# A change to a kernel

A Trainium2 kernel in raw Bass. Each change is traced through the code before it is run; then its result is given, and at the end why.

## The inputs

From the reference program:

~~~python
D_MODEL = 1024
BATCH = 1
SEQ = 512
DEPTH = 2
N_A = DEPTH // 2
N_B = DEPTH - N_A
PLE_DIM = 256
N_HEADS = 16
HEAD_DIM = 64
ROPE_DIM = 32
QK_DIM = HEAD_DIM + ROPE_DIM
Q_LORA = 384
KV_LORA = 256
MIX_WIDTH = N_HEADS * HEAD_DIM
MLA_IN = Q_LORA + KV_LORA + ROPE_DIM + MIX_WIDTH
SB_IN = 2 * MIX_WIDTH
ROPE_THETA = 10000.0
Q_BLOCK = 128
EPS = 1e-6
N_A_LAYERS = DEPTH // 2
N_B_LAYERS = DEPTH - N_A_LAYERS
CHUNK = 128
A_EXPAND = 2
A_WIDTH = A_EXPAND * D_MODEL
A_GROUPS = 16
A_GROUP_DIM = A_WIDTH // A_GROUPS
N_Q_HEADS = D_MODEL // HEAD_DIM
N_KV_HEADS = max(1, N_Q_HEADS // 8)
Q_PER_KV = N_Q_HEADS // N_KV_HEADS
B_WIDTH = N_Q_HEADS * HEAD_DIM
KV_WIDTH = N_KV_HEADS * HEAD_DIM
WINDOW = 128
EPS_2 = 1e-5
_drawn_inputs = setup_inputs
def setup_inputs(seed=0):
    out = dict(first_inputs(seed))
    for name, value in second_inputs(seed + 1).items():
        if name != "x":
            out[name + "_2"] = value
    return out
def setup_inputs(seed=0):
    import zlib
    import numpy as np
    out = dict(_drawn_inputs(seed))
    spreads = {}
    factors = {'mla_ln_g': 8.0,
     'mla_q_norm_g': 8.0,
     'mla_kv_norm_g': 8.0,
     'mla_q_head_g': 8.0,
     'mla_k_head_g': 8.0,
     'kv_ln_g': 8.0,
     'sb_ln_g': 8.0,
     'a_norm_g_2': 8.0,
     'a_ln_g_2': 31.36,
     'a_ln_b_2': 28.855,
     'a_bs_2': 8.0,
     'kv_norm_g_2': 23.258,
     'b_kv_2': 19.404,
     'b_norm_g_2': 21.512,
     'b_bq_2': 8.0,
     'b_sinks_2': 182.264,
     'final_norm_g_2': 20.359}
    for name, (base, spread) in spreads.items():
        noise = np.random.default_rng([zlib.crc32(name.encode()), seed]).standard_normal(out[name].shape)
        drawn = base * np.exp(spread * noise) if base else spread * noise
        out[name] = __import__('jax').numpy.asarray(drawn.astype(out[name].dtype))
    for name, factor in factors.items():
        out[name] = (out[name] * factor).astype(out[name].dtype)
    return out
~~~

## The kernel

This version passes the check below. Parts that the changes do not touch are left out, as marked.

~~~python
import numpy as np
from contextlib import ExitStack
import concourse.bass as bass
from concourse import mybir
F32 = mybir.dt.float32
F32R = mybir.dt.float32r
I32 = mybir.dt.int32
ALU = mybir.AluOpType
ACT = mybir.ActivationFunctionType
AX = mybir.AxisListType
P = 128
T = 512
MB = T // P
D = 1024
KD = D // P
HEADS = 16
# ... lines 17 to 26 left out
NG = 96
# ... lines 28 to 61 left out
class Linear:
    def __init__(self, name, w, kt, groups, token_major, acts, items, by_tile=False):
        self.name, self.w, self.kt, self.groups, self.token_major, self.by_tile = name, w, kt, groups, token_major, by_tile
        self.acts, self.items = acts, items
        self.n = len(groups)
        self.lpg = groups[0][1] // P if by_tile else (kt + 1) // 2
class Chain:
    def __init__(self, eng, sem):
        self.eng, self.sem, self.n, self.off = eng, sem, 0, 0
    def mark(self, ins):
        ins.then_inc(self.sem, 1)
        self.n += 1
        return self.n
    def wait(self, n):
        self.eng.wait_ge(self.sem, n + self.off)
# ... lines 77 to 87 left out
def build(nc, ctx, ins, out, cols):
    sems = {}
    def S(name):
        if name not in sems:
            sems[name] = ctx.enter_context(nc.semaphore(name))
        return sems[name]
# ... lines 94 to 107 left out
    xT = keep("xT", [P, KD, T])
    stage = [keep(f"stage{s}", [P, 2, T]) for s in range(4)]
    SG = at[0]
    sg = keep("sg", [P, KD, T])
    tmp = [keep(f"tmp{s}", [P, T]) for s in range(2)]
    SGM = at[0]
    sgm = [keep(f"sgm{s}", [P, T]) for s in range(2)]
    sq = [keep(f"sq{s}", [P, T]) for s in range(2)]
    acc = keep("acc", [P, T])
    rstd = keep("rstd", [P, T])
    ncst = cols["inv_mla"][1]
    cst = keep("cst", [P, ncst])
    ident, keep_t, inv_mla = (cst[:, slice(*cols[n])] for n in ("ident", "keep_t", "inv_mla"))
# ... lines 121 to 126 left out
    ones = keep("ones", [P, P])
    gains_row = keep("gains_row", [NG, P])
    gains = keep("gains", [P, NG])
# ... lines 130 to 134 left out
    def put(name, shape, kb, dt=F32, of=None):
        off = (R2 if of is None else of) + int(kb * 1024)
        assert of is not None or off + int(np.prod(shape[1:])) * 4 <= R2 + R2_SIZE, name
        return nc.alloc_sbuf_tensor_at(name, shape, dt, offset=off)
# ... lines 139 to 211 left out
    bq_t = put("bq_t", [P, MB, P], 8, of=SGM)
    q_hi = [[put(f"q_hi{b}{s}", [P, T], 64 + 4 * b + 2 * s, F32R) for s in range(2)] for b in range(2)]
    q_lo = [put(f"q_lo{b}", [P, T], 72 + 2 * b, F32R) for b in range(2)]
    pw = [put(f"pw{s}", [P, MB, 256], 16 + 4 * s) for s in range(2)]
    pwT = [put(f"pwT{s}", [P, MB, 256], 24 + 4 * s) for s in range(2)]
# ... lines 217 to 223 stand in the diff
        v = small[:, sm[0]:sm[0] + n]
        sm[0] += n
        if len(shape) == 2:
            v = v.rearrange("p (a b) -> p a b", b=shape[1])
        if len(shape) == 3:
            v = v.rearrange("p (a b c) -> p a b c", b=shape[1], c=shape[2])
        return v
    lat_ss = little(2 * MB)
    kr_ss = little(MB, 1)
    q_ss, k_ss = little(HEADS, MB), little(HEADS, MB)
    mx, nb, ssum, rsum, esink = little(MB), little(MB), little(MB), little(MB), little(MB)
    nb_w, ssum_w, es_w = ([little(MB) for _ in range(2)] for _ in range(3))
    neg_sink = little(HEADS)
    mx_w = [little(MB) for _ in range(2)]
    bn_st = little(MB, 4, 6)
    bn_mv = little(MB, 2)
# ... lines 240 to 245 stand in the diff
    sin_t = keep("sin_t", [P, MB, 16])
    cos_t = keep("cos_t", [P, MB, 16])
# ... lines 248 to 255 left out
    OB = [(o_bh[:, k, :], o_bl[:, k, :]) for k in range(KD)]
    first_item, n_items = {}, 0
    for name, n in (("p0", 2), ("h_mla", 8), ("latent", 5), ("o_mla", 8), ("x0", 8), ("h_kv", 8), ("h_sb", 8), ("o_sb", 8),
                    ("p1", 2), ("x1", 8), ("h_g", 8), ("y", 16), ("h_bq", 8), ("h_bkv", 8), ("o_b", 8)):
        first_item[name] = n_items
        n_items += n
    def items(name, a=0, b=99):
        return [first_item[name] + k for k in range(a, b)]
# ... lines 264 to 270 left out
    def columns(a, b, step=T):
        return [(c, min(step, b - c)) for c in range(a, b, step)]
# ... lines 273 to 275 left out
    LINEARS = [
# ... lines 277 to 283 left out
        Linear("out0", ins["mla_w_out"][0], 8, columns(T, D), False, OM, items("o_mla")),
        Linear("gate0", ins["ple_w_gate"][0], 8, columns(0, D), False, A1, items("x0")),
        Linear("sh_k", w_sh, 8, columns(0, D), False, A0, items("h_kv")),
        Linear("sh_v", w_sh, 8, columns(D, 2 * D), True, A0, items("h_kv")),
        Linear("sb_gate", w_sb, 8, columns(D, 2 * D), False, A1, items("h_sb")),
        Linear("sb_q", w_sb, 8, columns(0, T), False, A1, items("h_sb")),
        Linear("sb_q2", w_sb, 8, columns(T, D), False, A1, items("h_sb"), by_tile=True),
        Linear("out1", ins["sb_w_out"][0], 8, columns(0, D), False, A0, items("o_sb")),
        Linear("proj1", ins["ple_w_proj"][1], 2, columns(0, D), False, PT_, items("p1")),
        Linear("gate1", ins["ple_w_gate"][1], 8, columns(0, D), False, A1, items("x1")),
        Linear("g_v", w_g, 8, columns(GW, 2 * GW), True, A0, items("h_g")),
        Linear("g_u", w_g, 8, columns(0, GW), False, A0, items("h_g")),
        Linear("g_g", w_g, 8, columns(2 * GW, 3 * GW), False, A0, items("h_g")),
        Linear("g_out", ins["a_w_out_2"][0], 16, columns(0, D), False, Y, items("y")),
        Linear("b_q0", w_b, 8, columns(0, T), True, A0, items("h_bq")),
# ... lines 299 to 305 stand in the diff
               "g_out": ("x_new", 24), "b_out": ("x_new", 32),
               "gate1": ("g_read", 0), "g_v": ("g_read", 8), "g_u": ("g_read", 24), "g_g": ("g_read", 40)}
    bank_free = {"mla_gate0": [("mla_cq_read", 4), ("src_ready", source(first_item["latent"] + 4))], "mla_gate1": [("mla_gate1_read", 7)] * 2}
    group_read = []
    for L in LINEARS:
        lin[L.name] = L
        L.load0, L.group0 = len(loads), n_groups
        L.read, L.read0 = read_by.get(L.name, (L.name + "_read", 0))
        for g, (c0, w) in enumerate(L.groups):
            group_read.append((L.read, L.read0 + 4 * (g + 1)))
            if L.by_tile:
                for c in range(c0, c0 + w, P):
                    loads.append((L, 0, L.kt, c, P))
# ... lines 319 to 328 left out
        if L.name in bank_free:
# ... lines 330 to 332 left out
    def result_bank(m, half):
        return ps[4 * ((lin["b_out"].group0 + half) % 2) + m]
# ... lines 335 to 347 left out
    def gain(name, k=0, rows=P):
        c = GAIN[name] + k
        return gains[0:rows, c:c + 1]
# ... lines 351 to 358 left out
    def _(sp_):
        sp_.dma_start(cst[:, :], ins["consts"][:, 0:ncst]).then_inc(S("cst_in"), 16)
        sp_.dma_start(p_tok[:, :, :], ins["p"][0, 0].rearrange("(m p) c -> p m c", p=P)).then_inc(S("p0_in"), 16)
        def load(r, i=None):
# ... lines 363 to 365 left out
            if r >= 4:
                sp_.wait_ge(S("lo_ready"), turn + (r - 3))
            src = src[:, :, c0:c0 + w] if i is None else src[:, :, bass.ds(i * (2 * T) + c0, w)]
            sp_.dma_start(slab(stage[r % 4], L, nk, w), src).then_inc(loaded[r % 4], 16)
        for r in range(end_load("proj0")):
            load(r)
        for m in range(MB):
            sp_.dma_start(x_tok[:, m, :], ins["x"][0, m * P:(m + 1) * P, :]).then_inc(S(f"x_in{m}"), 16)
        for L in LINEARS[1:]:
            if L.name in LOOPED:
                with sp_.Fori(0, L.n // 2) as i:
                    for r in range(L.load0, L.load0 + 2 * L.lpg):
                        load(r, i)
            else:
                for r in range(L.load0, end_load(L.name)):
# ... lines 381 to 397 stand in the diff
                pe.wait_ge(S("o2_read"), HEADS)
                pe.wait_ge(S("src_ready"), source(first_item["p1"] + 1))
            if G == 1:
                pe.wait_ge(S("x_new"), 4)
            if G == lin["out1"].group0 + 1:
                pe.wait_ge(S("ws_ok"), 4)
            if G == lin["b_out"].group0 + 1:
                pe.wait_ge(S("ow_read"), HEADS)
            if G in (lin["g_g"].group0, lin["g_g"].group0 + 1):
                pe.wait_ge(S("sv_read"), GROUPS + (4 if G % 2 == 0 else 8))
            if G == lin["g_v"].group0 + 2:
                pe.wait_ge(S("ws_bias"), 4)
            if G in norm_bank:
                pe.wait_ge(S("rstd_ok"), norm_bank[G])
            banks = ps[4 * (G % 2):4 * (G % 2) + 4]
            if G >= 2:
                pe.wait_ge(S(group_read[G - 2][0]), group_read[G - 2][1] + (0 if i is None else 8 * i))
            w = L.groups[g][1]
            def products(k, n):
                r = L.load0 + g * L.lpg + k // 2
# ... lines 418 to 424 stand in the diff
                if k % 2 == 0:
                    pe.wait_ge(S("lo_ready"), (r + 1) + (0 if i is None else 2 * L.lpg * i))
                pe.wait_ge(S("act_lo"), L.items[k] + 1)
                if k in before:
                    before[k]()
                if r == len(loads) - 1:
                    if k == L.kt - 1:
                        for n in range(4):
                            products(k - 1, n)
                            products(k, n).then_inc(S("bank_done"), 1)
                    continue
                for n in range(4):
                    if L.name == "mla_cq" and g == k == 0:
                        pe.wait_ge(S("x_new"), 4 + n + 1)
# ... lines 439 to 445 left out
        def linear(name, r=None, before={}, late={}, second={}):
            L = lin[name]
            if name in LOOPED:
                with pe.Fori(0, L.n // 2) as i:
                    for g in range(2):
                        group(L, g, i)
            else:
                for g in range(L.n):
                    group(L, g, before={**({**before, **({} if r is None else norm(r, L.group0))} if g == 0 else {}), **(second if g == 1 else {}),
                                           **(late if g == L.n - 1 else {})})
        norm_bank = {lin[name].group0 + 1: r + 1 for r, name in enumerate(("mla_cq", "sh_k", "g_v", "b_q0"))}
        def token_sums(r, bank, c):
            pe.wait_ge(S("acc_done"), 7 * (r + 1))
            for m in range(MB):
                t = pe.matmul(bank[:, c + m:c + m + 1], acc[:, m * P:(m + 1) * P], ones[:, 0:1], start=True, stop=True)
            t.then_inc(S("norm_done"), 1)
        def norm(r, G):
            bank = ps[4 * ((G + 1) % 2) + 3]
            def sums():
                pe.wait_ge(S(group_read[G - 1][0]), group_read[G - 1][1])
                token_sums(r, bank, 0)
            def spread():
                pe.wait_ge(S("diag_ok"), r + 1)
                pe.matmul(bank[:, :], ones[:, :], sq[0][:, :], start=True, stop=True).then_inc(S("rstd_done"), 1)
# ... lines 470 to 474 left out
        pe.transpose(ps[7][:, NG:NG + MB], pos_f[:, :], ident[0:MB, 0:MB]).then_inc(S("gains_T"), 1)
# ... lines 476 to 508 left out
        def mla_gate_tile(L, j, bank, a, b):
# ... lines 510 to 514 left out
            wh, wl = slab(w_hi[r % 2], L, KD, P), slab(w_lo[r % 2], L, KD, P)
# ... lines 516 to 524 left out
        def to_T(s, ring, sem, bank=6):
            for m in range(MB):
                t = pe.transpose(ps[bank][0:QK, m * P:(m + 1) * P], ring[s][:, m, :], ident)
            t.then_inc(S(sem), 1)
# ... lines 529 to 572 left out
        def out_rows(l, a, b, tiles, last):
# ... lines 574 to 577 left out
            wh, wl = slab(w_hi[r % 2], L, nk, w), slab(w_lo[r % 2], L, nk, w)
            for n in tiles:
                at = n * P - c0
                for k in range(a, b):
                    pe.wait_ge(S("act_lo"), L.items[k] + 1)
                    sl = slice(at, at + P)
# ... lines 584 to 586 left out
        def mla_step(h, s, i):
            first, last = h == 0, h == HEADS - 1
# ... lines 589 to 591 left out
            if first:
                pe.wait_ge(S(group_read[G + 3][0]), group_read[G + 3][1])
# ... lines 594 to 610 left out
        G = lin["kv_up"].group0
# ... lines 612 to 690 left out
        G = lin["sb_q"].group0
        assert G % 2 == 0
        def q_tile(j, a, b):
            L = lin["sb_q2"]
            r = L.load0 + j
            if a == 0:
                pe.wait_ge(S("lo_ready"), r + 1)
                if j < 2:
                    pe.wait_ge(S(group_read[G - 1][0]), group_read[G - 1][1])
                else:
                    pe.wait_ge(S("sb_q2_read"), j - 1)
            wh, wl = slab(w_hi[r % 2], L, KD, P), slab(w_lo[r % 2], L, KD, P)
# ... lines 703 to 738 left out
        def ws_sums():
            G = lin["g_v"].group0
            pe.wait_ge(S("ws_ok"), 4)
            pe.wait_ge(S(group_read[G][0]), group_read[G][1])
# ... lines 743 to 763 left out
        G = lin["b_q1"].group0
        assert G % 2 == 0
        def keys_and_q():
            pe.wait_ge(S(group_read[G - 1][0]), group_read[G - 1][1])
# ... lines 768 to 797 left out
        def win_values(h, s, e, first=False):
            pe.wait_ge(S("pwT_ok"), h + 1)
            if h >= HEADS - 3:
                pe.wait_ge(S("pwT_end"), h - (HEADS - 4))
            if not first:
                pe.wait_ge(S("ow_read"), h)
            for j in range(MB):
                n = min(256, T - j * P)
                t = pe.matmul(ps[W_OUT][:, j * P:j * P + n], v_dup[:, e, j, :], pwT[s][:, j, 0:n],
                              start=j == 0, stop=j == MB - 1, skip_group_check=True)
            t.then_inc(S("ow_done"), 1)
        def win_q(i, bank=W_Q):
# ... lines 810 to 815 left out
        def gate_tile(j, a, b):
# ... lines 817 to 824 left out
            wh, wl = slab(w_hi[r % 2], L, KD, P), slab(w_lo[r % 2], L, KD, P)
            for k in range(a, b):
                mm = three(ps[W_Q][:, :], wh[:, k, :], wl[:, k, :], *L.acts[k], k == 0, k == KD - 1)
            if b == KD:
                mm.then_inc(S("ring_used"), 1)
        def win_step(h):
            i, s = h // 2, h % 2
            gate = i + 1 < PAIRS
            if h + 2 < HEADS:
                pe.wait_ge(S("wexp_done"), h + 1)
                win_scores(h + 2, s, (h + 2) // 8)
            if s == 0 and i + 2 < PAIRS:
# ... lines 837 to 842 stand in the diff
                pe.wait_ge(S("b_q1_read"), 4)
                pe.wait_ge(S("kv_dup"), 2)
                pe.wait_ge(S("bq_hi"), 2)
# ... lines 846 to 855 left out
        pe.wait_ge(S("b_q1_read"), 2)
        win_q(1, W_PROBS)
        gate_tile(0, 0, KD)
# ... lines 859 to 881 stand in the diff
        ahead = [0]
        def split_to(r, i=None):
            while ahead[0] <= r:
# ... lines 885 to 895 left out
        def hi(s):
            src, h, _ = parts(s)
            name, k = item(s)
            if name in ROUND:
                act.wait_ge(S("x_new"), 8 * ROUND[name] + k + 1)
                act.activation(h, xT[:, k, :], ACT.Identity, scale=gain(name, k)).then_inc(S("act_hi"), 1)
# ... lines 902 to 906 left out
        def group_done(L, g, i=None):
            act.wait_ge(S("ring_used"), L.load0 + (g + 1) * L.lpg + (0 if i is None else i * 2 * L.lpg))
        def linear(name, read=None, extra=(), first=None, further=False, near=False):
            L, extra = lin[name], list(extra)
            def reads(g, banks, i=None):
                if read:
                    if L.load0 + (g + 1) * L.lpg < len(loads):
                        group_done(L, g, i)
                    for n in banks:
                        read(L, g if i is None else g + 2 * i, n, ps[4 * ((L.group0 + g) % 2) + n])
            def groups(count, i=None):
                for g in range(count):
                    for j in range(L.lpg):
                        split_to(L.load0 + g * L.lpg + j + 1, i)
                        if g and j < 2:
                            reads(g - 1, range(4) if L.lpg == 1 else range(2 * j, 2 * j + 2), i)
                        if extra:
                            extra.pop(0)()
                end = L.load0 + count * L.lpg
                split_to(end + (0 if near else 1), i)
                if first:
                    first()
                reads(count - 1, range(2), i)
                if further:
                    split_to(end + 2, i)
                reads(count - 1, range(2, 4), i)
            if name in LOOPED:
                n = 3 if further else 1 if near else 2
                split_to(L.load0 + n - 1)
                assert ahead[0] == L.load0 + n
                with act.Fori(0, L.n // 2) as i:
                    ahead[0] = L.load0 + n
                    groups(2, i)
                ahead[0] = end_load(name) + n
            else:
                groups(L.n)
            assert not extra
        def square(r, k):
            act.wait_ge(S("x_new"), 8 * r + k + 1)
            if k >= 2 or r:
                act.wait_ge(S("acc_done"), 7 * r + (max(1, k - 2) if k >= 2 else 0))
            act.activation(sq[k % 2][:, :], xT[:, k, :], ACT.Square).then_inc(S("sq_done"), 1)
        def chunk(t, k):
            return t[:, k, :] if isinstance(k, int) else t[:, bass.ds(k, 1), :]
        def silu_gate(L, g, n, bank):
            k = 4 * g + n
            act.wait_ge(S(L.read), k + 1)
            act.activation(sg[:, k, :], sg[:, k, :], ACT.Silu).then_inc(S("sg_ready"), 1)
# ... lines 955 to 958 left out
        def normed_rows(t, r):
            def read(L, g, n, bank):
                if g == 0 and n == 0:
                    act.wait_ge(S("nrm_ok"), r + 1)
                act.activation(t[:, n, g * T:(g + 1) * T], bank[:, :], ACT.Identity, scale=nrm[:, n:n + 1]).then_inc(S(L.read), 1)
# ... lines 964 to 966 left out
        act.dma_start(gains_row[:, :], ins["gains"]).then_inc(S("rows_in"), 16)
# ... lines 968 to 991 left out
        def the_masks():
# ... lines 993 to 998 left out
            act.activation(ident_r[:, :], ident, ACT.Copy).then_inc(S("masks_ok"), 1)
# ... lines 1000 to 1007 left out
        def latent_squares(rows):
            for m in rows:
                for (a, b), to in (((0, Q_LORA), lat_ss[:, m:m + 1]), ((Q_LORA, Q_LORA + KV_LORA), lat_ss[:, MB + m:MB + m + 1]),
                                   ((Q_LORA + KV_LORA, 672), kr_ss[:, m, :])):
                    last = act.activation(lat_sq[:, m, a:b], proj[:, m, a:b], ACT.Square, accum_out=to)
            last.then_inc(S("lat_sq"), 1)
# ... lines 1014 to 1024 left out
        def squares(src, n, step):
            if step:
                act.wait_ge(S("tok_red"), step)
            act.activation(sq_tok[:, :, 0:n].rearrange("p m (h d) -> p m h d", h=4), src, ACT.Square).then_inc(S("tok_sq"), 1)
# ... lines 1029 to 1035 left out
        def kv_read(L, g, n, bank):
            act.activation(kv_tok[:, 2 * g:2 * g + 2, n, :], bank[:, :].rearrange("p (a c) -> p a c", a=2), ACT.Identity,
                           scale=lat_ss[:, MB + n:MB + n + 1]).then_inc(S(L.read), 1)
# ... lines 1039 to 1050 left out
        def head_T(h, s, sem, to, g, ok, bank=6):
            act.wait_ge(S(sem), h + 1)
            if not (isinstance(h, int) and h < 2):
                act.wait_ge(S("s_done"), MB * (h - 1))
            act.activation(to[s][0:QK, :], ps[bank][0:QK, :], ACT.Identity, scale=gain(g, 0, QK)).then_inc(S(ok), 1)
# ... lines 1056 to 1059 left out
        def probs(h, s, between=None):
            if h:
                act.wait_ge(S("pT_done"), h)
            for r, j in enumerate(reversed(range(MB))):
# ... lines 1064 to 1068 left out
                scale = q_ss[:, h, j:j + 1] if isinstance(h, int) else q_ss[:, bass.ds(h, 1), j]
                act.activation(pr[:, QRY_COL[j]:QRY_COL[j] + n], ps[b][:, c:c + n], ACT.Exp, bias=nb[:, j:j + 1],
                               scale=scale, accum_out=ssum[:, j:j + 1]).then_inc(S("exp_done"), 1)
# ... lines 1072 to 1077 left out
        def o_hi(pair, buf, sem, name, t=tmp[0]):
# ... lines 1079 to 1131 left out
        def sigmoid(l, r, after):
            def read(L, g, n, bank):
                k = 4 * g + n
                if k >= 2:
                    act.wait_ge(S("x_new"), 8 * r + k - 1)
# ... lines 1137 to 1165 left out
        def soft(h, s, first=False):
# ... lines 1167 to 1175 left out
            for p, (_, a, b) in enumerate(PIECES):
                link.wait(done[p])
                done[p] = link.mark(act.activation(z[:, a:b], z[:, a:b], ACT.Exp, scale=-1.0))
            for p, (_, a, b) in enumerate(PIECES):
                link.wait(done[p])
# ... lines 1181 to 1240 left out
        def v_read(L, g, n, bank):
            if g == 0 and n == 0:
                act.wait_ge(S("nrm_ok"), 3)
            act.activation(v_g[:, 4 * g:4 * g + 4, n, :], bank[:, :].rearrange("p (g d) -> p g d", g=4), ACT.Identity,
                           scale=nrm[:, n:n + 1]).then_inc(S(L.read), 1)
# ... lines 1246 to 1270 left out
        def x_square(r, after=None):
            def read(L, g, n, bank):
                k = 4 * g + n
# ... lines 1274 to 1281 stand in the diff
            def do():
                hi_two(name, t)()
                hi_two(name, t + 1)()
# ... lines 1285 to 1287 left out
        def win_q(i, bank=W_Q):
# ... lines 1289 to 1291 left out
            act.activation(q_hi[i % 2][0][:, :], ps[bank][:, :], ACT.Copy, scale=HD ** -0.5).then_inc(S("bq_hi"), 1)
        def win_probs(h, s, between=None):
# ... lines 1294 to 1296 left out
            for n in range(MB):
# ... lines 1298 to 1301 left out
                act.activation(pw[s][:, n, a:256], ps[W_SCORES[s] + n // 2][:, c + a:c + 256], ACT.Exp, bias=nb_w[s][:, n:n + 1],
                               accum_out=ssum_w[s][:, n:n + 1])
            act.activation(es_w[s], nb_w[s], ACT.Exp, bias=sink[:, h:h + 1]).then_inc(S("wexp_done"), 1)
# ... lines 1305 to 1314 left out
        def gate_tanh(j):
# ... lines 1316 to 1318 left out
            act.activation(sgm[j % 2][:, :], sg[:, j, :], ACT.Tanh).then_inc(S("tanh_ok"), 1)
        def win_pair(i):
# ... lines 1321 to 1324 left out
            if i > 0:
                o_hi(i - 1, o_bh, "ow_read", "o_b", tmp[(i - 1) % 2])
# ... lines 1327 to 1337 left out
        win_q(1, bank=W_PROBS)
        win_probs(0, 0)
        split_to(lin["b_gate"].load0 + 1)
# ... lines 1341 to 1353 stand in the diff
        ahead = [0]
        def split_to(r, i=None):
            while ahead[0] <= r:
# ... lines 1357 to 1365 left out
        def lo(s):
# ... lines 1367 to 1369 left out
            if name in ROUND:
                dve.scalar_tensor_tensor(l, xT[:, k, :], gain(name, k), h, ALU.mult, ALU.subtract).then_inc(S("act_lo"), 1)
# ... lines 1372 to 1376 left out
        def group_done(L, g, i=None):
            dve.wait_ge(S("ring_used"), L.load0 + (g + 1) * L.lpg + (0 if i is None else i * 2 * L.lpg))
        def linear(name, read=None, extra=(), then=None, first=None, further=False, near=False):
            L, extra = lin[name], list(extra)
            def reads(g, banks, i=None):
                if read:
                    if L.load0 + (g + 1) * L.lpg < len(loads):
                        group_done(L, g, i)
                    at = g if i is None else g + 2 * i
                    for n in banks:
                        read(L, at, n, ps[4 * ((L.group0 + g) % 2) + n])
                        if then and n % 2:
                            then(at, n - 1)
            def groups(count, i=None):
                for g in range(count):
                    for j in range(L.lpg):
                        split_to(L.load0 + g * L.lpg + j + 1, i)
                        if g and j < 2:
                            reads(g - 1, range(4) if L.lpg == 1 else range(2 * j, 2 * j + 2), i)
                        if extra:
                            extra.pop(0)()
                end = L.load0 + count * L.lpg
                split_to(end + (0 if near else 1), i)
                if first:
                    first()
                reads(count - 1, range(2), i)
                if further:
                    split_to(end + 2, i)
                reads(count - 1, range(2, 4), i)
            if name in LOOPED:
                n = 3 if further else 1 if near else 2
                split_to(L.load0 + n - 1)
                assert ahead[0] == L.load0 + n
                with dve.Fori(0, L.n // 2) as i:
                    ahead[0] = L.load0 + n
                    groups(2, i)
                ahead[0] = end_load(name) + n
            else:
                groups(L.n)
            assert not extra
        def chunk(t, k):
            return t[:, k, :] if isinstance(k, int) else t[:, bass.ds(k, 1), :]
        def add_square(r, k):
            if k == 0:
                return
            dve.wait_ge(S("sq_done"), 8 * r + k + 1)
            if k > 1:
                dve.wait_ge(S("acc_done"), 7 * r + k - 1)
            dve.tensor_tensor(acc[:, :], sq[0][:, :] if k == 1 else acc[:, :], sq[k % 2][:, :], ALU.add).then_inc(S("acc_done"), 1)
        def mean_square(r, eps, sums):
            dve.wait_ge(S("norm_done"), r + 1)
            dve.tensor_scalar(nrm, sums, 1.0 / D, eps, ALU.mult, ALU.add).then_inc(S("nrm_in"), 1)
            dve.wait_ge(S("nrm_ok"), r + 1)
        def norm(r, eps, name):
            def do():
# ... lines 1432 to 1436 left out
                dve.wait_ge(S("rstd_done"), r + 1)
                dve.tensor_copy(rstd[:, :], bank[:, :]).then_inc(S("rstd_ok"), 1)
# ... lines 1439 to 1441 left out
        def normed_to(t, r, scale=None):
# ... lines 1443 to 1460 left out
        dve.memset(minus_half, -0.5).then_inc(S("half_set"), 1)
        dve.memset(ones[:, :], 1.0).then_inc(S("ones_ok"), 1)
# ... lines 1463 to 1466 left out
        dve.tensor_copy(gains[:, :], ps[7][:, 0:NG]).then_inc(S("gains_ok"), 1)
        dve.tensor_copy(pos[:, :], ps[7][:, NG:NG + MB]).then_inc(S("gains_ok"), 1)
        def take_x(k):
            dve.wait_ge(S("x_T"), k + 1)
            dve.tensor_copy(xT[:, k, :], ps[(k + 4) % KD][:, :]).then_inc(S("x_new"), 1)
# ... lines 1472 to 1483 left out
        def angles():
# ... lines 1485 to 1499 left out
            dve.tensor_scalar(turns, turns, float(np.pi / 2), None, ALU.add).then_inc(S("angles"), 2)
# ... lines 1501 to 1527 left out
        def latent(k):
# ... lines 1529 to 1531 left out
            dve.tensor_scalar(tmp[s % 2][:, :], ps[lat_bank(k)][:, :], gain("latent", k), None, ALU.mult).then_inc(S("src_ready"), 1)
# ... lines 1533 to 1563 left out
        G = lin["kv_up"].n - 1
        linear("kv_up", head_sums(k_ss, 4 * HD, "k", (G,)), near=True)
        dve.wait_ge(S("q_ss_ok"), 4)
        def maxima(h):
            def scaled(j, n):
                link.wait(n)
                scale = q_ss[:, h, j:j + 1] if isinstance(h, int) else q_ss[:, bass.ds(h, 1), j]
                dve.scalar_tensor_tensor(nb[:, j:j + 1], mx[:, j:j + 1], -1.0, scale, ALU.mult, ALU.mult).then_inc(S("nb_done"), 1)
            last = None
            for r, j in enumerate(reversed(range(MB))):
# ... lines 1574 to 1578 left out
                last = (j, n)
                if r == 0:
                    scaled(*last)
                    last = None
# ... lines 1583 to 1595 left out
        def o_gate(h, s, pair, bank, done, read, name, t=tmp[0], lag=0):
# ... lines 1597 to 1638 left out
        def add_out(l):
            def read(L, g, n, bank):
                k = 4 * g + n
                dve.tensor_tensor(xT[:, k, :], xT[:, k, :], bank[:, :], ALU.add).then_inc(S("src_ready"), 1)
# ... lines 1643 to 1645 left out
        def add_gated(r, after):
            def read(L, g, n, bank):
# ... lines 1648 to 1651 left out
                dve.tensor_tensor(xT[:, k, :], xT[:, k, :], sgm[k % 2][:, :], ALU.add).then_inc(S("x_new"), 1)
# ... lines 1653 to 1656 left out
        def add_tile(n, bank):
            dve.tensor_tensor(xT[:, n, :], xT[:, n, :], bank[:, :], ALU.add).then_inc(S("src_ready"), 1)
# ... lines 1659 to 1668 left out
        def rest_of_layer(l, r, after, meanwhile=nothing):
# ... lines 1670 to 1701 left out
        def sb_pair(i, second=False):
# ... lines 1703 to 1725 left out
        sb_pair(1, second=True)
# ... lines 1727 to 1743 left out
        def ws_bias():
            G = lin["g_v"].group0
# ... lines 1746 to 1752 left out
            dve.tensor_tensor(bs_all[:, :, :], bs_all[:, :, :], ws_b[:, :, :], ALU.add).then_inc(S("ws_bias"), 1)
        linear("g_v", v_stats, [nothing, nothing, norm(2, 1e-5, "g_v")] + [nothing] * 4 + [ws_bias])
        def v_moments():
# ... lines 1756 to 1761 left out
            dve.tensor_scalar(bn_rs, bn_mv[:, :, 1], 1e-5, None, ALU.add).then_inc(S("bn_in"), 1)
# ... lines 1763 to 1780 left out
        with dve.Fori(0, GROUPS // 8) as i:
            for s in range(8):
# ... lines 1783 to 1785 left out
                dve.scalar_tensor_tensor(v_g[:, bass.ds(g, 1), :, :], ps[s][:, :].rearrange("p (c t) -> p c t", c=MB),
                                         gains[:, bass.ds(g + GAIN["ln_g"], 1)], bias, ALU.mult, ALU.add)\
                   .then_inc(S("sv_read"), 1)
        dve.wait_ge(S("sv_read"), 8 + GROUPS)
        linear("g_g", normed_to(sgm, 2), then=two_gated, further=True)
# ... lines 1791 to 1798 stand in the diff
                if k:
                    add_square(r, k - 1)
            return read
        linear("g_out", add_x(3, "h_bq"), further=True)
# ... lines 1803 to 1805 left out
        def q_rows(L, g, n, bank):
            c = L.groups[g][0]
            dve.scalar_tensor_tensor(bq_tok[:, c // P:c // P + 4, n, :], bank[:, :].rearrange("p (i d) -> p i d", i=4), nrm[:, n:n + 1],
                                     bq_all[:, c:c + T].rearrange("p (i d) -> p i d", i=4), ALU.mult, ALU.add).then_inc(S(L.read), 1)
# ... lines 1810 to 1825 left out
        def win_normalize(h, s):
            dve.wait_ge(S("wexp_done"), h + 1)
# ... lines 1828 to 1839 left out
        def win_q_lo(i, bank=W_Q):
# ... lines 1841 to 1845 left out
        def gate_read(j):
            dve.wait_ge(S("ring_used"), lin["b_gate"].load0 + j + 1)
            dve.scalar_tensor_tensor(sg[:, j, :], ps[W_Q][:, :], 0.5, rstd[:, :], ALU.mult, ALU.mult).then_inc(S("b_gate_read"), 1)
# ... lines 1849 to 1889 left out
        L = lin["b_q1"]
# ... lines 1891 to 1899 left out
        split_to(lin["b_gate"].load0 + 1)
        for i in range(PAIRS - 1):
            win_pair(i)
# ... lines 1903 to 1915 stand in the diff
        def root(ap, n, given, count, ready):
            if given:
                pool.wait_ge(S(given), count)
            return pool.tensor_tensor(ap, ap, minus_half[:, 0:n], ALU.pow).then_inc(S(ready), 1)
        pool.wait_ge(S("x_in3"), 16)
        for w, name in enumerate(("mla_q_head_g", "mla_k_head_g")):
            pool.dma_start(head_g[:, w, :], ins[name][0].partition_broadcast(P)).then_inc(S("head_in"), 16)
        def extra_input(l):
            pool.dma_start(p_tok[:, :, :], ins["p"][l, 0].rearrange("(m p) c -> p m c", p=P)).then_inc(S("p_in"), 16)
        for k in range(1, KD):
            pool.wait_ge(S("sq_done"), k + 1)
            if k > 1:
                pool.wait_ge(S("acc_done"), k - 1)
            pool.tensor_tensor(acc[:, :], sq[0][:, :] if k == 1 else acc[:, :], sq[k % 2][:, :], ALU.add).then_inc(S("acc_done"), 1)
# ... lines 1930 to 1933 left out
        def rotate(to, src, w, s, add_sem):
# ... lines 1935 to 1937 left out
            pool.tensor_tensor(to, to, rope_b[s][:, :, :], ALU.add).then_inc(S(add_sem), 1)
# ... lines 1939 to 2003 left out
        pool.wait_ge(S("x_new"), 16)
        def kq_parts(pair, s, kq):
# ... lines 2006 to 2008 left out
            for t, h in ((kT_sh, kb), (qT_sb, qb)):
                last = pool.tensor_copy(h[head_rows(s), :], of_pair(t))
            link(last)
            for t, h, l in ((kT_sh, kb, kb[head_rows(s, True), :]), (qT_sb, qb, ql[head_rows(s), :])):
                for c in (T // 2, 0):
                    cs = slice(c, c + T // 2)
                    last = pool.tensor_tensor(l[:, cs], of_pair(t, cs), h[head_rows(s), cs], ALU.subtract)
            last.then_inc(S("kq_ok"), 1)
# ... lines 2017 to 2050 left out
        pool.dma_start(bkv_all[:, :], ins["b_kv_2"].partition_broadcast(P)).then_inc(S("rows2_in"), 16)
        pool.wait_ge(S("sgm_free"), 2 + GROUPS)
        pool.dma_start(bq_all[:, :], ins["b_bq_2"][0].partition_broadcast(P)).then_inc(S("rows2_in"), 16)
        pool.dma_start(sink[:, :], ins["b_sinks_2"][0].partition_broadcast(P)).then_inc(S("sink_in"), 16)
# ... lines 2055 to 2067 left out
        def win_rotate(i):
# ... lines 2069 to 2072 left out
            pool.tensor_tensor(to[:, :, :], to[:, :, :], bq_t[:, :, :], ALU.add).then_inc(S("bq_ok"), 1)
# ... lines 2074 to 2084 left out
        def gate_silu(j):
            pool.wait_ge(S("tanh_ok"), j + 1)
            link(pool.tensor_scalar(sgm[j % 2][:, :], sgm[j % 2][:, :], 1.0, None, ALU.add))
            pool.tensor_tensor(sg[:, j, :], sgm[j % 2][:, :], sg[:, j, :], ALU.mult).then_inc(S("sg_ready"), 1)
        def win_o_lo(i):
            pool.wait_ge(S("act_hi"), i + (first_item["o_b"] + 1))
            pool.wait_ge(S("bq_ok"), i + 1)
            pool.tensor_tensor(o_bl[:, i, :], tmp[i % 2][:, :], o_bh[:, i, :], ALU.subtract).then_inc(S("act_lo"), 1)
            pool.wait_ge(S("act_lo"), i + (first_item["o_b"] + 1))
# ... lines 2094 to 2100 left out
        for half in range(2):
            pool.tensor_tensor(k_dup[:, :, :, half * HD:(half + 1) * HD], r, t, ALU.add).then_inc(S("k_dup"), 1)
# ... lines 2103 to 2109 left out
        for s in range(2):
            pool.tensor_copy(k_hz[s][head_rows(s), :, :], k_hl[s][head_rows(s), :, :]).then_inc(S("k2_z"), 1)
            pool.wait_ge(S("k2_z"), s + 1)
# ... lines 2113 to 2118 stand in the diff
            gate_silu(i)
            if i + 3 < PAIRS:
                if i + 3 == 4:
                    pool.wait_ge(S("b_q1_read"), 4)
                win_rotate(i + 3)
# ... lines 2124 to 2130 stand in the diff
_GAINS = ["mla_ln_g", "kv_ln_g", "sb_ln_g", "a_norm_g_2", "kv_norm_g_2", "b_norm_g_2", "final_norm_g_2", "mla_q_norm_g", "mla_kv_norm_g"]
def kernel(**inputs):
    import concourse.bacc as bacc
# ... lines 2134 to 2137 left out
    gains = [np.reshape(inputs[name], -1) for name in _GAINS]
    for name in ("mla_q_head_g", "mla_k_head_g"):
        gains += [np.reshape(inputs[name], -1)[:HD], np.ones(P - HD, inputs[name].dtype)]
    gains.append(np.ones(64 * P - sum(g.size for g in gains), gains[0].dtype))
    gains += [np.reshape(inputs[name], -1) for name in ("a_ln_g_2", "a_ln_b_2")]
    arrays["gains"] = np.concatenate(gains).reshape(NG, P)
    arrays["consts"] = consts
    ins = {name: nc.dram_tensor(f"in_{name}", a.shape, mybir.dt.from_np(a.dtype), kind="ExternalInput").ap() for name, a in arrays.items()}
# ... lines 2146 to 2149 left out
~~~

## The check

Each version is built for the chip and then run in the instruction-level simulator with its race detector on. The run must end, and the outputs must be finite and agree with the reference within bounds. A version can fail by a data race, a semaphore race, a deadlock, NaN or inf, wrong values, a read of memory that it has not written, or a refusal by the build. The simulator fills memory that was never written with NaN and refuses most reads of bytes that still belong to an earlier tile.

## Change 1, to the kernel above

~~~diff
--- before.py
+++ after.py
@@ -217,7 +217,8 @@
     bkv_all, bq_all = put("bkv_all", [P, KVW], 82), put("bq_all", [P, D], 0, of=SGM)
     cos2, sin2 = put("cos2", [P, MB, HD], 83), put("sin2", [P, MB, HD], 84)
     sink = put("sink", [P, HEADS], 85)
-    out_tok = put("out_tok", [P, MB, D], 32)
+    out_tok = put("out_tok", [P, MB, D], 16)
+    gain_row = put("gain_row", [P, D], 4, of=SGM)
     sm = [0]
     def little(*shape):
         n = int(np.prod(shape))
@@ -240,6 +241,7 @@
     bn_rs = little(MB)
     bn_nm = little(MB)
     nrm = little(MB)
+    mean0, mean1 = little(MB), little(MB)
     minus_half = little(HEADS * MB)
     ang, turns = little(MB, 16), little(MB, 16)
     assert sm[0] <= 640, sm[0]
@@ -299,7 +301,7 @@
         Linear("b_kv", ins["w_kv_2"], 8, columns(0, KVW), True, A1, items("h_bkv")),
         Linear("b_q1", w_b, 8, columns(T, D), True, A0, items("h_bq")),
         Linear("b_gate", w_b, 8, columns(D, 2 * D), False, A0, items("h_bq"), by_tile=True),
-        Linear("b_out", ins["b_w_out_2"][0], 8, columns(0, D), False, OB, items("o_b")),
+        Linear("b_out", ins["b_w_out_2"][0], 8, columns(0, D), True, OB, items("o_b")),
     ]
     lin, loads, n_groups = {}, [], 0
     read_by = {"out0a": ("src_ready", source(first_item["x0"]) - 1), "out0": ("src_ready", source(first_item["x0"]) + 3), "out1": ("src_ready", source(first_item["x1"]) - 1),
@@ -381,17 +383,24 @@
                     load(r)
                     if r == 3:
                         sp_.dma_start(masks[:, :], ins["consts"][:, cols["neg_tri"][0]:cols["window"][1]]).then_inc(S("masks_in"), 16)
-        for h in range(2):
-            for m in (0, 2, 1, 3):
-                sp_.wait_ge(S(("out_act", "out_dve")[m // 2]), 2 * h + m % 2 + 1)
+        for m in range(MB):
+            for h in range(2):
+                if m == MB - 1 and h == 0:
+                    sp_.wait_ge(S("out_act"), 1)
+                else:
+                    sp_.wait_ge(S("out_dve"), min(2 * m + h + 1, 2 * MB - 1))
                 sp_.dma_start(out[0, m * P:(m + 1) * P, h * T:(h + 1) * T], out_tok[:, m, h * T:(h + 1) * T]).then_inc(S("stored"), 16)
         sp_.wait_ge(S("stored"), 16 * 8)
     @block.tensor
     def _(pe):
-        def three(bank, wh, wl, mh, ml, start, stop):
-            pe.matmul(bank, wh, mh, start=start, stop=False)
-            pe.matmul(bank, wh, ml, start=False, stop=False)
-            return pe.matmul(bank, wl, mh, start=False, stop=stop)
+        def three(bank, wh, wl, mh, ml, start, stop, seeded=False):
+            pe.matmul(bank, wh, mh, start=start and not seeded, stop=False, skip_group_check=seeded)
+            pe.matmul(bank, wh, ml, start=False, stop=False, skip_group_check=seeded)
+            return pe.matmul(bank, wl, mh, start=False, stop=stop, skip_group_check=seeded)
+        def residual(g, m):
+            for f in range(4):
+                pe.matmul(result_bank(m, g)[:, f * P:(f + 1) * P], xT[:, 4 * g + f, m * P:(m + 1) * P], ident,
+                          start=f == 0, stop=False, is_transpose=True, skip_group_check=True)
         def group(L, g, i=None, before={}):
             G = L.group0 + g
             if G == lin["out1"].group0 + 1:
@@ -418,7 +427,8 @@
                 wh, wl, (ah, al) = w_hi[r % 2], w_lo[r % 2], L.acts[k]
                 sl = slice(n * P, (n + 1) * P)
                 if L.token_major:
-                    return three(banks[n][:, 0:w], ah[:, sl], al[:, sl], wh[:, k % 2, 0:w], wl[:, k % 2, 0:w], k == 0, k == L.kt - 1)
+                    return three(banks[n][:, 0:w], ah[:, sl], al[:, sl], wh[:, k % 2, 0:w], wl[:, k % 2, 0:w], k == 0, k == L.kt - 1,
+                                 L.name == "b_out")
                 return three(banks[n][:, :], wh[:, k % 2, sl], wl[:, k % 2, sl], ah, al, k == 0, k == L.kt - 1)
             for k in range(L.kt):
                 r = L.load0 + g * L.lpg + k // 2
@@ -837,6 +847,11 @@
                 win_q(i + 2)
             if s and gate:
                 gate_tile(i + 1, 2, 5)
+            if h >= HEADS - 2:
+                pe.wait_ge(S("x_new"), 32)
+                pe.wait_ge(S("wexp_done"), h + 1)
+                for m in (2 * s, 2 * s + 1):
+                    residual(0, m)
             if h > 0:
                 win_values(h - 1, 1 - s, (h - 1) // 8, first=h == 1)
             else:
@@ -859,23 +874,10 @@
         for h in range(HEADS):
             win_step(h)
         pe.wait_ge(S("wexp_done"), HEADS)
-        linear("b_out", before={1: lambda: win_values(HEADS - 1, 1, 1)})
-        for k in range(KD):
-            pe.wait_ge(S("fin_ready"), k + 1)
-            if k % 4 == 0:
-                G = lin["b_out"].group0 + k // 4
-                pe.wait_ge(S(group_read[G][0]), group_read[G][1])
-            if k == 3:
-                for n, (sem, count, t) in enumerate((("acc_done", 7 * 4 + 6, acc), ("sq_done", 8 * 4 + 8, sq[1]))):
-                    pe.wait_ge(S(sem), count)
-                    for m in range(MB):
-                        last = pe.matmul(result_bank(3, 1)[:, T - MB + m:T - MB + m + 1], t[:, m * P:(m + 1) * P], ones[:, 0:1],
-                                         start=n == m == 0, stop=n == 1, skip_group_check=True)
-                last.then_inc(S("norm_done"), 1)
-                pe.wait_ge(S("nrm_in"), 5)
+        def residuals():
             for m in range(MB):
-                t = pe.transpose(result_bank(m, k // 4)[:, (k % 4) * P:(k % 4 + 1) * P], sg[:, k, m * P:(m + 1) * P], ident)
-            t.then_inc(S("fin_T"), 1)
+                residual(1, m)
+        linear("b_out", before={1: lambda: win_values(HEADS - 1, 1, 1)}, second={0: residuals})
     @block.scalar
     def _(act):
         link = Chain(act, S("act_chain"))
@@ -1274,8 +1276,6 @@
                 if after:
                     hi(first_item[after] + k)
                 square(r, k)
-                if not after:
-                    act.activation(sg[:, k, :], xT[:, k, :], ACT.Identity, scale=gain("final", k)).then_inc(S("fin_ready"), 1)
             return read
         linear("g_out", x_square(3, "h_bq"), further=True)
         def hi_four(name, t):
@@ -1341,13 +1341,15 @@
         for i in range(PAIRS):
             win_pair(i)
         o_hi(PAIRS - 1, o_bh, "ow_read", "o_b", tmp[(PAIRS - 1) % 2])
-        linear("b_out", x_square(4))
-        act.wait_ge(S("nrm_ok"), 5)
-        for h in range(2):
-            act.wait_ge(S("fin_T"), 4 * h + 4)
-            for m in range(2):
-                act.activation(out_tok[:, m, h * T:(h + 1) * T], result_bank(m, h)[:, :], ACT.Identity, scale=nrm[:, m:m + 1])\
-                   .then_inc(S("out_act"), 1)
+        def token_squares(L, g, n, bank):
+            if g:
+                act.wait_ge(S("bank_done"), n + 1)
+            if 4 * g + n > 1:
+                act.wait_ge(S("fin_sq"), 4 * g + n - 1)
+            act.activation((acc, rstd)[n % 2][:, :], bank[:, :], ACT.Square, scale=1.0 / 32, accum_out=(mean0, mean1)[g][:, n:n + 1]).then_inc(S("fin_sq"), 1)
+        linear("b_out", token_squares)
+        act.wait_ge(S("fin_nrm"), MB)
+        act.activation(out_tok[:, MB - 1, 0:T], out_tok[:, MB - 1, 0:T], ACT.Identity, scale=nrm[:, MB - 1:MB]).then_inc(S("out_act"), 1)
     @block.vector
     def _(dve):
         link = Chain(dve, S("dve_chain"))
@@ -1791,8 +1793,6 @@
         def add_x(r, after=None):
             def read(L, g, n, bank):
                 k = 4 * g + n
-                if not after and g:
-                    dve.wait_ge(S("bank_done"), n + 1)
                 dve.tensor_tensor(xT[:, k, :], xT[:, k, :], bank[:, :], ALU.add).then_inc(S("x_new"), 1)
                 if after and k:
                     lo(first_item[after] + k - 1)
@@ -1903,13 +1903,26 @@
         win_probs_T(HEADS - 3, 1)
         last_pair()
         win_out(HEADS - 1)
-        linear("b_out", add_x(4))
-        mean_square(4, 1e-5, result_bank(3, 1)[:, T - MB:T])
-        for h in range(2):
-            dve.wait_ge(S("fin_T"), 4 * h + 4)
-            for m in (2, 3):
-                dve.tensor_scalar(out_tok[:, m, h * T:(h + 1) * T], result_bank(m, h)[:, :], nrm[:, m:m + 1], None, ALU.mult)\
-                   .then_inc(S("out_dve"), 1)
+        def store_block(m):
+            dve.wait_ge(S("fin_nrm"), m + 1)
+            if m < MB - 1:
+                dve.tensor_scalar(out_tok[:, m, 0:T], out_tok[:, m, 0:T], nrm[:, m:m + 1], None, ALU.mult).then_inc(S("out_dve"), 1)
+            dve.scalar_tensor_tensor(out_tok[:, m, T:D], result_bank(m, 1)[:, :], nrm[:, m:m + 1], gain_row[:, T:D], ALU.mult, ALU.mult)\
+               .then_inc(S("out_dve"), 1)
+        def token_blocks(L, g, n, bank):
+            if g == 0:
+                dve.wait_ge(S("gain_row"), 16)
+                dve.tensor_tensor(out_tok[:, n, 0:T], bank[:, :], gain_row[:, 0:T], ALU.mult).then_inc(S("fin_half"), 1)
+                if n == MB - 1:
+                    dve.wait_ge(S("fin_sq"), MB)
+                    link(dve.tensor_scalar(mean0, mean0, 1e-5, None, ALU.add))
+                return
+            dve.wait_ge(S("fin_sq"), MB + n + 1)
+            dve.tensor_scalar(nrm[:, n:n + 1], mean0[:, n:n + 1], mean1[:, n:n + 1], None, ALU.add).then_inc(S("fin_mean"), 1)
+            if n:
+                store_block(n - 1)
+        linear("b_out", token_blocks)
+        store_block(MB - 1)
     @block.gpsimd
     def _(pool):
         link = Chain(pool, S("pool_chain"))
@@ -2113,6 +2126,8 @@
         win_q_twice(0)
         win_rotate(2)
         win_q_twice(1)
+        pool.wait_ge(S("rstd_done"), 4)
+        pool.dma_start(gain_row[:, :], ins["gains"][48:56, :].rearrange("k p -> (k p)").partition_broadcast(P)).then_inc(S("gain_row"), 16)
         for i in range(PAIRS):
             if i + 2 < PAIRS:
                 win_q_twice(i + 2)
@@ -2124,7 +2139,9 @@
             if i > 0:
                 win_o_lo(i - 1)
         win_o_lo(PAIRS - 1)
-        root(nrm, MB, "nrm_in", 5, "nrm_ok")
+        for m in range(MB):
+            pool.wait_ge(S("fin_mean"), m + 1)
+            pool.tensor_tensor(nrm[:, m:m + 1], nrm[:, m:m + 1], minus_half[:, 0:1], ALU.pow).then_inc(S("fin_nrm"), 1)
 _INS = ["x", "p", "positions", "mla_w_in", "mla_w_q_up", "mla_w_kv_up", "mla_q_head_g", "mla_k_head_g", "mla_w_out", "w_kv_shared",
         "sb_w_in", "sb_w_out", "ple_w_proj", "ple_w_gate", "a_w_in_2", "a_ws_2", "a_bs_2", "a_w_out_2",
         "w_kv_2", "b_kv_2", "b_w_in_2", "b_bq_2", "b_sinks_2", "b_w_out_2"]
~~~

### Trace

Step 1. The hunks, in order.
- `out_tok` moves from R2+32 to R2+16 KiB. `gain_row`, [P, 1024] fp32, is laid at SGM+4 KiB.
- `mean0, mean1` add 8 columns to `small`.
- `b_out` becomes token-major.
- SP stores per token block on `out_dve` and `out_act`.
- `three` takes `seeded`. `residual(g, m)` transposes `xT` into `result_bank(m, g)`.
- `win_step` seeds group 0 at h = 14 and 15. The final transposes go, and `second={0: residuals}` seeds group 1.
- ACT drops its `fin_ready` write and gets `token_squares` over `acc`/`rstd`, plus one `out_act`.
- DVE drops its x update and gets `token_blocks` and `store_block`.
- Pool loads `gain_row` and does four single-column powers.

Step 2. Space in `small`: 8+4+64+64+20+24+16+8+96+8+4+4+4, plus 8 new, plus 64+128, is 524, under `assert sm[0] <= 640`. The `of=SGM` form skips the R2 bound by design.

Step 3. What lies under `gain_row`? `sgm` takes SGM+0..4 KiB, `sq` 4..8, `acc` 8..10 and `rstd` 10..12, so `gain_row` is exactly `sq[0]` and `sq[1]`. The DMA follows `pool.wait_ge(S("rstd_done"), 4)`. That increment sits on the `spread` matmul that reads `sq[0]` for r = 3. `sq[1]` was read by `add_square(3, 7)`, whose `acc_done` of 28 is awaited in `token_sums`, earlier on PE. The later users, `x_square(4)`, the `add_square` calls of `add_x(4)` and the final sums over `sq[1]`, are removed. Any other overlay in the left-out lines cannot be seen.

Step 4. Which rows are loaded? The first seven names of `_GAINS` give eight rows each, and `final_norm_g_2` is seventh, so rows 48 to 55. The slice `[48:56]` is right, and DVE waits for `gain_row` at 16 before the first read.

Step 5. Does the new `out_tok` (16..32 KiB) hit live data? `pw` is 16..24 and `pwT` 24..32. The first write is the `fin_half` multiply, after `group_done(L, 0)`, the full count of group 0's four slabs. `win_values(15)`, the last reader of `pwT[1]`, is at k = 1 of that group. PE matmuls complete in program order, as the Trainium skill's TensorE page states, so that count covers it. `win_values(15)` itself waits `pwT_ok` 16, after the last use of `pw`.

Step 6. `acc` also holds `bq_t`, and `rstd` feeds `gate_read`. ACT first writes them after group 0. PE needs `act_lo` for item 7 of `o_b`, given by Pool's `win_o_lo(7)` behind every `win_rotate`. Pool's `gate_silu(7)` waits `tanh_ok` 8; the tanh takes `sg` from `gate_read(7)`. The wait inside `gate_tanh` is left out, but ACT runs it before `b_out`.

Step 7. Banks. `b_q1`'s group is asserted even, `b_q1` has one group and `b_gate` two, so `b_out.group0` is odd: group 0 uses ps[4..7] and group 1 ps[0..3]. At h = 14 the seeds go to banks 4 and 5, at h = 15 to 6 and 7, after `wexp_done` of h+1, the end of ACT's reads of that head's scores. No more scores are issued at those steps. The value of `W_SCORES` is left out; the s-indexed pairing fits (4, 6). In the earlier version products at k = 0 already filled ps[4..7] before `win_values(15)`, so `W_OUT` lies below 4.

Step 8. Can the new wait for `wexp_done` 16 at h = 15, before `win_values(14)`, deadlock? For h up to 13 the step already waits `wexp_done` of h+1 before `win_values(h-1)`, so the order is established. DVE's `last_pair` is left out, so the last trip is not fully closed.

Step 9. Do accumulation bits survive the seed? f = 0 has `start=True`, clearing the whole bank's bits; f = 1..3 find them clear, overwrite and set. The skill's PSUM page says an fp32 transpose sets bits, unlike a 2-byte one. `xT` and `ident` are F32, so products with `start=False` add. `x_new` at 32 is the last `add_x(3)` increment, so `xT` is final. Group 1 is seeded at k = 0 by `before[0]()`, after the waits for `ow_read` 16 and `b_gate_read` 8.

Step 10. Orientation: ah[:, sl] stationary with 128 tokens and wh[:, k % 2, 0:512] moving gives [token, feature], and the seed is xT.T over the same columns. The last slab runs products(6, n), then products(7, n) with `bank_done`, and k = 0 is not in that branch.

Step 11. Statistics. `scale=1/32` squared is 1/1024. For index k above 1, `fin_sq` of k-1 means index k-2 is done with the shared scratch. DVE adds eps to `mean0` after `fin_sq` 4, linked. Column n waits `fin_sq` 5+n, `fin_mean` n+1, and Pool then gives `fin_nrm` n+1. `store_block` has one PSUM input, legal.

Step 12. Stores: `out_dve` reaches 2, 4, 6, then 7 for block 3. SP waits 1, 2, ..., 6, then `out_act` 1, then min(8, 7) = 7. `store_block` rescales in place what DVE wrote earlier; the `link` after `fin_half` of n = 3 completes those writes. ACT's block 3 is ordered through `fin_nrm` 4.

Step 13. Old waits: `b_out` no longer raises `x_new` past 32, and `group_read` of 36 and 40 was read only by the removed transposes. `nrm_ok` 5 and `fin_T` lose both ends.

Step 14. Do ACT and DVE meet in one bank? In group 0 `token_squares` reads bank n after `ring_used`, and `token_blocks` reads the same bank n after the same count, with nothing between them. In group 1 `fin_sq` orders them. No bytes are written, so it is not an ordinary race, but the skill's PSUM page counts two engines' reads of one bank at once as a collision on silicon. In the attention of the earlier version, `maxima` raises `nb_done` per j while `probs` reads `ps[b][:, c:c+n]` for j already done. Its four widths appear packed by column, so a like overlap seems tolerated, though the bank table is left out. This stays open.

Step 15. DVE's wait on `fin_sq` 4 at n = 3 comes after its own split for that trip. ACT reaches its squares by the same split count, and PE group 1 waits on none of the new semaphores, so no cycle shows.

Step 16. Forecast: values, counts and overlays all close on printed lines. The riskiest new access is the paired read of group 0's banks by ACT and DVE, which would be a bank conflict if reads alone count. The riskiest overlay, `gain_row` over `sq`, is closed by `pool.wait_ge(S("rstd_done"), 4)`. A pass is the likelier result.

Verdict before the run: it passes the check (chance of passing: 69 in 100).

### Result

The version failed with a data race.

~~~text
PsumBankConflict: PSUM bank conflict (core 0): DVE READ(ps4) and the earlier Activation READ(ps4) both use PSUM bank 4, partitions 0-31, and nothing orders them: the earlier instruction is Activation instruction #995 and engine DVE is only synchronized with Activation instructions through #994.
Prior Instruction I-9708 : ACT Activation wait:S[ring_used]>=185 out=[dt.float32@acc_67_set:[[512, 128], [1, 512]], dt.float32@small_82_set+324:[[640, 128], [1, 1]]] in=[dt.float32@ps4_set:[[512, 128], [1, 512]], 0, 0.03125, 0] func=ActivationFunctionType.Square  update:S[fin_sq]++1
Current Instruction I-12274 : DVE TensorTensor wait:S[gain_row]>=16 out=[dt.float32@out_tok_192_set:[[4096, 128], [1, 512]]] in=[dt.float32@ps4_set:[[512, 128], [1, 512]], dt.float32@gain_row_193_set:[[1024, 128], [1, 512]]] op=AluOpType.mult  update:S[fin_half]++1
~~~

## Trying a fix

Step 14 found it: bank 4 is group 0's n = 0. Activation #995, the `Square` raising `fin_sq` after `ring_used` 185, and the DVE multiply raising `fin_half` both read `ps4`. DVE knows ACT only through #994; each n needs `fin_sq` at n + 1 first.

~~~diff
--- before.py
+++ after.py
@@ -1913,4 +1913,5 @@
             if g == 0:
                 dve.wait_ge(S("gain_row"), 16)
+                dve.wait_ge(S("fin_sq"), n + 1)
                 dve.tensor_tensor(out_tok[:, n, 0:T], bank[:, :], gain_row[:, 0:T], ALU.mult).then_inc(S("fin_half"), 1)
                 if n == MB - 1:
~~~

Each group 0 bank is now read by DVE only after the ACT square of that bank; group 1 already waits for `fin_sq` at `MB + n + 1`. ACT's squares wait only on their own counts, behind the same split positions that DVE has passed, so no cycle appears. The main risk is a fault that the conflict hid: the accumulation onto transposed seeds, or a left-out overlay of `out_tok`. A pass remains likelier. Chance of passing: 80 in 100.

The patched version passed the check.

The pass confirms that the conflict is gone and that no deadlock came with it; the patched version was not run on a chip. The wait cures the fault, giving up the overlap of square and multiply on one bank. It makes `dve.wait_ge(S("fin_sq"), MB)` redundant. The forecast's "wait only on their own counts" is false: `act.wait_ge(S("bank_done"), n + 1)` and `group_done` await PE. Its split argument guesses at left-out lines.

## Why change 1 failed

The deciding rule is on the Trainium skill's PSUM page: two engines may not use one bank and quadrant at once, reads against reads included. There such ScalarE and VectorE reads raised `PSUM_COLLISION` and mostly returned wrong data, so on a chip overlapping reads would likely do the same. Before the change only DVE, through `add_x(4)`, read these `b_out` products; ACT's `x_square(4)` squared `xT`.

The trace in hindsight. Step 14 found the pair and then let it go with "a like overlap seems tolerated". That rested on `maxima` and `probs`, without any printed line showing which waits stand between them or which bank each uses; it is no evidence that the rule is lax. The words "so it is not an ordinary race" also missed that the check reports a bank conflict as a data race.

Step 16 named the paired read as the riskiest access, "a bank conflict if reads alone count", and still forecast a pass, although the page that step 14 had cited says that reads alone do count. Its claim that "values, counts and overlays all close on printed lines" is false as well: steps 3, 6, 7 and 8 each left something to lines that are not printed. Step 14's claim that `fin_sq` orders group 1 holds: DVE awaits `MB + n + 1` before it goes on to that group's banks. The 524 columns of step 2 recount correctly.

To carry over. When a change gives a bank and quadrant of PSUM a second reading engine, look for a wait, direct or through another engine, that puts one engine's read after the other's. A shared wait on the TensorE producer does not separate them, and two reads of one bank and quadrant at the same time conflict.
